# A change to a kernel

A Trainium2 kernel in raw Bass for eight cores. Each change is traced through the code before it is run; then its result is given, and at the end why.

## The inputs

From the reference program:

~~~python
D_MODEL = 1024
BATCH = 1
SEQ = 512
DEPTH = 1
GDN_HEADS = 4
GDN_DK = 64
GDN_DV = 64
GDN_CONV = 4
GDN_CHUNK = 64
MOBA_HEADS = 4
MOBA_HD = 64
MOBA_BLOCK = 256
MOBA_TOPK = 3
MOBA_QCHUNK = 32
MLA_HEADS = 4
MLA_Q_LORA = 192
MLA_KV_LORA = 128
MLA_NOPE = 64
MLA_ROPE = 32
MLA_V = 64
MLA_QBLOCK = 128
ROPE_THETA = 10000.0
S5_GROUP = 16
S5_GROUPS = 16
S5_WIDTH = S5_GROUP * S5_GROUPS
S5_STATE = 64
D_FF = 2816
FFN_CONV = 3
EPS = 1e-6
GDN_W = GDN_HEADS * GDN_DV
MOBA_W = MOBA_HEADS * MOBA_HD
MLA_W = MLA_HEADS * MLA_V
D_MIX = GDN_W + MOBA_W + MLA_W + S5_WIDTH
SPLITS = (GDN_HEADS * GDN_DK, GDN_HEADS * GDN_DK, GDN_W, GDN_W, GDN_HEADS, GDN_HEADS,
          MOBA_W, MOBA_W, MOBA_W,
          MLA_Q_LORA, MLA_KV_LORA, MLA_ROPE,
          S5_WIDTH)
N_IN = sum(SPLITS)
kernel_name = 'hymba_style_hybrid_trunk'
~~~

The reference program's inputs, by name, type and shape, before any split over the cores:

~~~text
x: float32 [1, 512, 1024]
norm1_g: float32 [1, 1024]
w_in: float32 [1, 1024, 2408]
gdn_conv_w: float32 [1, 4, 768]
gdn_a_log: float32 [1, 4]
gdn_dt_bias: float32 [1, 4]
gdn_norm_g: float32 [1, 64]
mla_q_norm_g: float32 [1, 192]
mla_w_uq: float32 [1, 192, 384]
mla_kv_norm_g: float32 [1, 128]
mla_w_ukv: float32 [1, 128, 512]
s5_lam_re: float32 [1, 16, 64]
s5_lam_im: float32 [1, 16, 64]
s5_b_re: float32 [1, 16, 64, 16]
s5_b_im: float32 [1, 16, 64, 16]
s5_c_re: float32 [1, 16, 16, 64]
s5_c_im: float32 [1, 16, 16, 64]
s5_d: float32 [1, 16, 16]
s5_log_dt: float32 [1, 16]
s5_glu_w: float32 [1, 256, 256]
s5_glu_b: float32 [1, 256]
w_out: float32 [1, 1024, 1024]
norm2_g: float32 [1, 1024]
ffn_w_up: float32 [1, 1024, 5632]
ffn_conv_w: float32 [1, 3, 5632]
ffn_w_down: float32 [1, 2816, 1024]
final_norm_g: float32 [1024]
~~~

## The kernel

This version passes the check below. Parts that the changes do not touch are left out, as marked.

~~~python
import math
from contextlib import ExitStack
import numpy as np
# ... lines 4 to 17 stand in the diff
HALO = 2
WIN = OWN + HALO
W0 = L - WIN
PAD = WIN
D = 1024
KD = D // P
H = 4
HD = 64
PAIRS = H // 2
CH = 64
NCH = L // CH
QC = 2
QT = QC * CH
# ... lines 31 to 35 left out
ST = G * NS // P
PROBS = 3
BLK = 4
DFF = 2816
JF = DFF // P
UPG = JF // 2
# ... lines 42 to 57 left out
CO, _at = {}, 0
for _n, _w in CONSTS:
    CO[_n] = _at
    _at += _w
CONST_COLS = _at
# ... lines 63 to 69 left out
UNIT = 4 * D
IN_UNITS = 6
U_TOK, U_LATE = 2, 5
U_OUT0 = IN_UNITS
U_UP0 = U_OUT0 + 2
# ... lines 75 to 83 stand in the diff
    def put(name, a):
        c[:a.shape[0], CO[name]:CO[name] + a.shape[1]] = a
    r = np.arange(P)
    j, i = r[:, None] % CH, np.arange(CH)[None, :]
    put("ident", np.eye(P, dtype=np.float32))
# ... lines 89 to 108 left out
    put("ropec", np.tile(np.concatenate([cos, cos]), (4, 1)))
# ... lines 110 to 141 left out
def weight_units(a):
    w_in, u = a["w_in"][0], np.zeros((UNITS, P, UNIT), np.float32)
    def cols(at, n, width=P):
# ... lines 145 to 148 left out
    for at, col, n in ((0, C_KR, 32), (32, C_KR + 16, 16), (48, C_KR, 16), (64, A_A, 4), (96, A_B, 4)):
# ... lines 150 to 170 left out
    up = a["ffn_w_up"][0].reshape(KD, P, 2, UPG, 256)
    u[U_UP0:U_UP0 + UPG] = up.transpose(3, 1, 0, 2, 4).reshape(UPG, P, UNIT)
    down = np.zeros((DPU * (UNITS - U_DOWN0), P, D), np.float32)
# ... lines 174 to 180 left out
def hybrid_core(nc, a):
    ctx = ExitStack()
    with ctx:
        def sb(name, shape, dt=F32):
            return ctx.enter_context(nc.sbuf_tensor(name, shape, dt))
        def sem(name):
            return ctx.enter_context(nc.semaphore(name))
        def sems(name):
            return [sem(f"{name}{p}") for p in range(PAIRS)]
        const = sb("const", [P, CONST_COLS])
# ... lines 191 to 193 left out
        rstd = sb("rstd", [P, L])
        fixed = sb("fixed", [P, 3])
        n1 = sb("n1", [P, KD])
        ones = sb("ones", [P, P])
        ident16 = sb("ident16", [WIN, WIN], BF16)
        mask16 = sb("mask16", [WIN, L], BF16)
        misc = sb("misc", [P, L])
# ... lines 201 to 208 stand in the diff
        GDN = 4 * 2 * L + 3 * L + 2 * 2 * QT
        expg = [sb(f"expg{p}", [P, QT]) for p in range(PAIRS)]
        glast = [sb(f"glast{p}", [P, NCH]) for p in range(PAIRS)]
        onorm = [sb(f"onorm{p}", [P, 2, QC]) for p in range(PAIRS)]
        mok = sb("mok", [P, PAIRS, L])
        moq = sb("moq", [P, PAIRS, WIN])
        mov = sb("mov", [P, BLK, 256])
        utok = sb("utok", [P, BLK, 256])
# ... lines 217 to 223 left out
        S5T = 2 * ST * P
        magz = sb("magz", [P, ST, WIN])
# ... lines 226 to 234 left out
        gate = sb("gate", [P, 2, WIN])
        q96 = sb("q96", [MLA_QK, H, WIN])
        probT = sb("probT", [P, 2, BLK, WIN])
# ... lines 238 to 255 stand in the diff
        for p in range(PAIRS):
            at, b, s = 0, {}, {}
            for n in ("KN", "LT", "KW", "KD"):
                b[n] = gdn[p][:, at:at + 2 * L].rearrange("p (c a i) -> p c a i", c=NCH, a=2)
                at += 2 * L
            for n in ("QD", "ATT"):
                b[n] = gdn[p][:, at:at + 2 * QT].rearrange("p (c a i) -> p c a i", c=QC, a=2)
                at += 2 * QT
            BLOCKED = at
            for n in ("DT", "M1", "U"):
                s[n] = gdn[p][:, at:at + L].rearrange("p (c i) -> p c i", c=NCH)
                at += L
# ... lines 268 to 274 stand in the diff
            stack_of.append(s)
        k0_raw = stack_of[0]["U"].rearrange("p c i -> p (c i)")
        rA, rB = (mov[0:4].rearrange("p b n -> p (b n)")[:, L * n:L * n + L] for n in range(2))
# ... lines 278 to 287 left out
        k96 = late[0:MLA_QK, 0:H * L].rearrange("p (h t) -> p h t", h=H)
        mlav = late[:, H * L:H * L + D].rearrange("p (b n) -> p b n", b=BLK)
# ... lines 290 to 302 stand in the diff
        both_parts = ps[:, 4 * L:8 * L].rearrange("p (h q c a i) -> p h q c a i", h=2, q=PAIRS, c=NCH // 2, a=2)
        beta_k = utok[:].rearrange("p b n -> p (b n)").rearrange("p (c a i) -> p c a i", c=NCH, a=2)
        YT = ps[0:CH, 2 * L:4 * L].rearrange("p (c n) -> p c n", c=NCH)
        WB = ps[:, 2 * L:4 * L]
# ... lines 307 to 313 stand in the diff
        tile_used = [sem(f"tile_used{b}") for b in range(2)]
        act_step, dve_step, pool_step = sem("scalar_step"), sem("vector_step"), sem("pool_step")
        cleared, identity_set, blocks_clear, pad_clear, masks16 = (sem(n) for n in (
            "constants_set", "identity_set", "blocks_cleared", "pad_cleared", "bf16_masks_ready"))
        s_n1, sq_ready, sq_added, gained, raw_used, rms_ps, rstd_ready, h_ready, k0_conv = (sem(n) for n in (
            "gain1_loaded", "squares", "squares_added", "frame_times_gain", "unnormed_used", "square_sums", "rstd_ready",
            "h_ready", "k0_convolved"))
        conv0, silu_done, row_act, row_dve = (sem(n) for n in (
            "conv_first_tap", "silu_done", "rows_by_scalar", "rows_by_vector"))
        qsq, q_ready = sem("q_squares"), sem("q_normed")
        pre_ps, pre_act, pre_dve, late_ps, late_act, late_dve = (sems(n) for n in (
# ... lines 325 to 331 left out
        V_NEW, O_SUMS, O_HALF, O_NORMED, MIXED = range(1, 6)
# ... lines 333 to 343 left out
        (cq_fac, kv_fac, cq_ready, kv_ready, q_copied, krot, kcopy) = (
            sem(n) for n in ("cq_factor", "ckv_factor", "cq_normed", "ckv_normed", "mla_q_copied", "rope_key",
                             "rope_key_copied"))
        sc_ps, sc_max, p_exp, diag_ready, pT_ps, pT_ready, pv_done, attmix = (sem(n) for n in (
            "scores", "scores_max", "prob_exp", "norm_diagonal", "prob_transposed", "probT_ready", "pv_done",
# ... lines 349 to 359 stand in the diff
            return vec[lo:hi, VO[name] + col:VO[name] + col + n]
        ident, istack = C("ident"), C("istack")
        S = lambda k: s5p[:, k, :]
        def blocks(t, c):
            return t[:, c].rearrange("p a i -> p (a i)")
        def flat(t):
            return t.rearrange("p c i -> p (c i)")
        def half(t, e):
            return t[HD * e:HD * e + HD]
        def ps3(b, n=NCH, at=0):
            return bank(b, n * CH, at).rearrange("p (c i) -> p c i", c=n)
        PARTS = {n: 8 for n in ("misc", "k0", "v0", "k1", "v1", "ckv", "mk0", "mk1", "mvA", "mvB", "uA", "uB")}
        PARTS.update(q=2, su=2, zm=4, cq=2)
# ... lines 373 to 382 left out
        slot_of = [u % RING if u < U_UP0 else FFN_SLOTS[(u - U_UP0) % len(FFN_SLOTS)] for u in range(UNITS)]
        turn = [slot_of[:u + 1].count(slot_of[u]) for u in range(UNITS)]
        def loaded(u):
# ... lines 386 to 398 stand in the diff
            out = []
            for name in plan:
                out += [(name.split()[0], int(name.split()[1]))] if " " in name else tile(name)
# ... lines 402 to 406 left out
        def woven(main, fill):
            out, n = [], 0
            for m, step in enumerate(main):
# ... lines 410 to 413 left out
                upto = round(len(fill) * share)
# ... lines 415 to 448 left out
        TN = {n: i for i, n in enumerate(TILES)}
        UNIT_FREE = {0: [done("k1")], 1: [done("ckv")], 2: [done("uB")], 3: [done("su")], 4: [done("zm")],
                     5: [done("mlavB"), (glu_ps, 2)]}
# ... lines 452 to 465 stand in the diff
        wide_free = {}
        last = None
# ... lines 468 to 483 left out
        def _(sp):
# ... lines 485 to 494 left out
            for u in range(1, UNITS):
                for s, n in slot_free(u):
                    sp.wait_ge(s, n)
                if u == U_UP0:
                    sp.wait_ge(krot, 1)
                    sp.dma_start(x2[:], a["window"]).then_inc(s_win, 16)
                pieces = slots[slot_of[u]]
                n = UNIT // len(pieces)
                for i, piece in enumerate(pieces):
                    m = n if u < UNITS - 1 else min(n, D * (JF - DPU * (UNITS - 1 - U_DOWN0)) - n * i)
# ... lines 505 to 515 stand in the diff
            def mm(out, lhsT, rhs, start=True, stop=True):
                return pe.matmul(out, lhsT, rhs, start=start, stop=stop)
            def weights_of(name):
                if name in ("misc", "k0", "v0"):
                    pe.wait_ge(first_loaded[SUB[name][1]], 16)
                elif name in SUB:
                    pe.wait_ge(*loaded(SUB[name][0]))
                elif name in ("mvA", "mvB", "uA", "uB"):
                    pe.wait_ge(*loaded(U_TOK))
            def project(name, i):
# ... lines 526 to 539 left out
                elif name in ("mvA", "mvB", "uA", "uB"):
                    m, k0 = 2 * (name[-1] == "B") + i // 4, 2 * (i % 4)
                    first, col = (P * m, 0) if name[0] == "m" else (P * m - PAD, 256)
# ... lines 543 to 611 left out
            for step, arg in ORDER:
# ... lines 613 to 824 left out
                elif step == "pv":
# ... lines 826 to 839 left out
                    ins.then_inc(pv_done, 1)
            for k in range(KD):
                if k % 4 == 0:
                    pe.wait_ge(x2_ready, k // 4 + 1)
# ... lines 844 to 895 stand in the diff
            def link(ins):
                chain_n[0] += 1
                ins.then_inc(act_step, 1)
                act.wait_ge(act_step, chain_n[0])
# ... lines 900 to 908 left out
            for step, arg in ORDER:
# ... lines 910 to 933 left out
                elif step == "evac":
# ... lines 935 to 939 left out
                        act.wait_ge(*done(name))
# ... lines 941 to 950 stand in the diff
                            act.activation(gq[:, p], bank(b, QT, QW * p + CONV), ACT.Copy,
                                           scale=V("conv", 6 * 3 + p)).then_inc(conv0, 1)
                    elif name == "qss":
                        act.wait_ge(*done(name))
                        link(act.activation(gqs[:].rearrange("p a t -> p (a t)"), bank(b, PAIRS * QT), ACT.Ln,
                                            bias=fixed[:, 0:1]))
                        act.activation(gqs[:].rearrange("p a t -> p (a t)"), gqs[:].rearrange("p a t -> p (a t)"), ACT.Exp,
                                       scale=-0.5, bias=fixed[:, 1:2]).then_inc(free, 1)
# ... lines 959 to 1002 left out
                    elif name in ("mlak0", "mlak1"):
                        for e in range(2):
                            ins = act.activation(k96[0:HD, 2 * int(name[-1]) + e], bank(b)[HD * e:HD * e + HD], ACT.Copy)
                        ins.then_inc(free, 1)
                    elif name in ("mlavA", "mlavB"):
                        m = 2 * (name == "mlavB")
                        act.activation(mlav[:, m:m + 2].rearrange("p m n -> p (m n)"), bank(b), ACT.Copy).then_inc(free, 1)
                elif step == "silu":
# ... lines 1011 to 1013 left out
                    if name == "k0":
# ... lines 1015 to 1021 stand in the diff
                        act.activation(gqs[:].rearrange("p a t -> p (a t)"), t, ACT.Square).then_inc(qsq, 1)
                elif step == "rows" and arg == 0:
                    act.wait_ge(*used("misc"))
                    act.activation(rA, misc[64:68, :], ACT.Identity, bias=V("dtb", lo=64, hi=68)).then_inc(row_act, 1)
                    act.activation(rC, misc[96:100, :], ACT.Tanh, scale=0.5).then_inc(row_act, 1)
# ... lines 1027 to 1031 left out
                    act.activation(rB, rB, ACT.Ln, bias=fixed[0:4, 2:3]).then_inc(row_act, 1)
                elif step == "rows":
                    act.wait_ge(row_dve, 2)
                    act.activation(rB, rows[0:4, :], ACT.Exp).then_inc(row_act, 1)
                    act.activation(rows[96:100, :], rD, ACT.Exp).then_inc(row_act, 1)
                elif step == "gnorm":
                    p = arg
                    t = flat(stack_of[p]["U"])
# ... lines 1040 to 1046 stand in the diff
                elif step == "gates":
                    p = arg
                    b, s = blocks_of[p], stack_of[p]
                    act.wait_ge(pre_ps[p], GAMMA)
                    act.activation(glast[p][:], ps3(6 + p)[:, :, CH - 1], ACT.Exp).then_inc(pre_act[p], 1)
# ... lines 1052 to 1058 stand in the diff
                    act.activation(flat(s["DT"]), flat(s["DT"]), ACT.Exp).then_inc(pre_act[p], 1)
                elif step in ("m1", "yt"):
# ... lines 1061 to 1064 left out
                elif step == "guw":
# ... lines 1066 to 1068 left out
                    act.activation(blocks_of[p]["W"].rearrange("p c a i -> p (c a i)"), WB, ACT.Copy,
                                   scale=-1.0).then_inc(late_act[p], 1)
# ... lines 1071 to 1099 left out
                elif step == "score":
# ... lines 1101 to 1107 left out
                    act.activation(prob[u % PROBS], bank(6 + u % 2)[0:WIN], ACT.Exp, bias=smx[:, 1, u:u + 1], scale=SCALE[m],
                                   accum_out=smx[:, 2, u:u + 1]).then_inc(p_exp, 1)
                elif step == "pt":
                    u = arg
                    if u >= 2:
                        act.wait_ge(pv_done, u - 1)
                    act.wait_ge(pT_ps, u + 1)
                    act.activation(probT[:, u % 2].rearrange("p k q -> p (k q)"), bank(0, BLK * WIN),
                                   ACT.Copy).then_inc(pT_ready, 1)
                elif step == "pv" and arg % 2:
# ... lines 1118 to 1185 stand in the diff
            def link(ins):
                chain_n[0] += 1
                ins.then_inc(dve_step, 1)
                dve.wait_ge(dve_step, chain_n[0])
            def taps(dst, b, at, col, name):
                for tap, back in ((2, 1), (1, 2), (0, 3)):
                    n = dst.shape[1]
                    skip = max(0, back - at)
                    src = k0_raw[:, 0:n - skip] if name == "k0" else bank(b, n - skip, at + skip - back)
                    ins = dve.scalar_tensor_tensor(dst[:, skip:], src,
                                                   V("conv", 6 * tap + col), dst[:, skip:], ALU.mult, ALU.add)
                    if back < 3:
                        link(ins)
                return ins
# ... lines 1200 to 1203 left out
            for step, arg in ORDER:
# ... lines 1205 to 1267 left out
                elif step == "evac":
                    name = arg
                    b, free = tile_bank(name), used(name)[0]
                    if name == "misc":
                        dve.wait_ge(*done(name))
                        dve.wait_ge(rstd_ready, 1)
                        dve.tensor_tensor(misc[:], bank(b), rstd[:], ALU.mult).then_inc(free, 1)
                    elif name == "k0":
                        dve.wait_ge(*done(name))
                        dve.tensor_tensor(k0_raw, bank(b), rstd[:], ALU.mult).then_inc(free, 1)
                        dve.wait_ge(*used(name))
# ... lines 1279 to 1290 stand in the diff
                        for p in range(PAIRS):
                            ins = taps(gq[:, p], b, QW * p + CONV, p, name)
                        ins.then_inc(free, 1)
                    elif name == "qss":
                        dve.wait_ge(*used(name))
                        dve.tensor_tensor(gq[:], gq[:], gqs[:], ALU.mult).then_inc(q_ready, 1)
# ... lines 1297 to 1302 left out
                        dve.tensor_tensor(r1, bank(b, WIN, 2 * WIN), C("ropec", WIN, off=W0), ALU.mult)
# ... lines 1304 to 1308 left out
                        dve.tensor_tensor(ropet[0:32, 0], misc[0:32], C("ropec", hi=32), ALU.mult)
                        link(dve.tensor_tensor(ropet[0:32, 1], misc[32:64], C("ropes", lo=32, hi=64), ALU.mult))
                        dve.tensor_tensor(k96[HD:MLA_QK, 0], ropet[0:32, 0], ropet[0:32, 1], ALU.add).then_inc(krot, 1)
                elif step == "rows" and arg == 0:
# ... lines 1313 to 1321 left out
                    dve.tensor_tensor(rD.rearrange("p (c i) -> p c i", c=NCH),
                                      gam[:, :, CH - 1:CH].broadcast_to([4, NCH, CH]), gam, ALU.subtract).then_inc(row_dve, 1)
                elif step == "rows":
                    dve.wait_ge(row_act, 5)
                    dve.tensor_tensor(rows[64:68, :], rC, rB, ALU.mult).then_inc(row_dve, 1)
                elif step == "gates":
# ... lines 1328 to 1334 stand in the diff
                    link(dve.tensor_tensor(s["DT"], ps3(6 + p), tokc(0, p), ALU.subtract))
                    dve.scalar_tensor_tensor(s["DT"], s["DT"], 0.0, C("dmask").unsqueeze(1).broadcast_to([P, NCH, CH]),
                                             ALU.min, ALU.add).then_inc(pre_dve[p], 1)
                    dve.wait_ge(pre_dve[p], K_NORMED)
                    dve.wait_ge(pre_ps[p], BETA)
# ... lines 1340 to 1346 stand in the diff
                    b, s = blocks_of[p], stack_of[p]
                    dve.wait_ge(pre_ps[p], KK)
                    dve.wait_ge(pre_act[p], DECAY)
# ... lines 1350 to 1353 left out
                    ins.then_inc(pre_dve[p], 1)
# ... lines 1355 to 1370 left out
                    dve.tensor_tensor(stack_of[p]["U"], ps3(4 + p), tokc(1, p), ALU.mult).then_inc(pre_dve[p], 1)
# ... lines 1372 to 1392 left out
                        dve.tensor_copy(s["state"][:, 1], kv).then_inc(state_ready[p], 1)
                    else:
                        dve.wait_ge(state_ready[p], c)
                        dve.scalar_tensor_tensor(s["state"][:, c + 1], s["state"][:, c], glast[p][:, c:c + 1], kv,
                                                 ALU.mult, ALU.add).then_inc(state_ready[p], 1)
# ... lines 1398 to 1476 left out
                elif step == "diag":
                    u = arg
                    dve.wait_ge(p_exp, u + 1)
                    if u >= PROBS:
                        dve.wait_ge(pT_ps, u - PROBS + 1)
# ... lines 1482 to 1546 stand in the diff
            def link(ins):
                chain_n[0] += 1
                ins.then_inc(pool_step, 1)
                pool.wait_ge(pool_step, chain_n[0])
# ... lines 1551 to 1553 left out
            pool.memset(fixed[:, 0:1], EPS).then_inc(cleared, 1)
# ... lines 1555 to 1567 left out
            for step, arg in ORDER:
                if step == "s5tab":
# ... lines 1570 to 1575 left out
                    for l in range(7):
                        n = 1 << l
                        lo, up = slice(P - n, P), slice(P - 2 * n, P - n)
# ... lines 1579 to 1609 left out
                elif step == "gv":
# ... lines 1611 to 1617 stand in the diff
                elif step == "horner":
# ... lines 1619 to 1640 left out
                elif step == "bu" and arg:
# ... lines 1642 to 1652 left out
                    pool.tensor_tensor(rot4[:, 1, :, 0], rot4[:, 1, :, 0], x0[:, 4], ALU.add).then_inc(rot_sum, 1)
                elif step == "scan":
                    pool.wait_ge(unrot, 1)
                    pool.tensor_tensor(prod[:, 0], prod[:, 0], prod[:, 1], ALU.add).then_inc(xs_ready, 1)
                    pool.tensor_tensor(prod[:, 2], prod[:, 2], prod[:, 3], ALU.subtract).then_inc(xs_ready, 1)
                elif step == "evac" and arg == "mlaq":
                    pool.wait_ge(xs_ready, 2)
                    pool.wait_ge(krot, 1)
# ... lines 1661 to 1670 stand in the diff
    from concourse.bass_utils import run_bass_kernel_spmd as _run
    a = {n: _np.asarray(inputs[n]) for n in _INS}
    nc = _bacc.Bacc("TRN2", target_bir_lowering=False, num_devices=1)
    shared = {"weights": weight_units(a), "vectors": vectors(a), "gain": _np.ascontiguousarray(a["final_norm_g"][None, :])}
    x = _np.concatenate([_np.zeros((L - OWN, D), _np.float32), a["x"][0]])
    maps = []
    for core in range(CORES):
# ... lines 1678 to 1685 left out
~~~

## The check

Each version is built for the chip and then run in the instruction-level simulator with its race detector on. The run must end, and the outputs must be finite and agree with the reference within bounds. A version can fail by a data race, a semaphore race, a deadlock, NaN or inf, wrong values, a read of memory that it has not written, or a refusal by the build. The simulator fills memory that was never written with NaN and refuses most reads of bytes that still belong to an earlier tile.

## Change 1, to the kernel above

~~~diff
--- before.py
+++ after.py
@@ -4,14 +4,13 @@
 import concourse.bass as bass
 from concourse import mybir
 F32 = mybir.dt.float32
-F32R = mybir.dt.float32r
 BF16 = mybir.dt.bfloat16
 ALU = mybir.AluOpType
 ACT = mybir.ActivationFunctionType
 AX = mybir.AxisListType
 CORES = 8
 RING = 3
-SPLIT = 5
+FFN_COLS = 66
 P = 128
 L = 512
 OWN = L // CORES
@@ -75,9 +74,7 @@
 U_DOWN0 = U_UP0 + UPG
 DPU = 4
 UNITS = U_DOWN0 + -(-JF // DPU)
-TAIL = 3
 WARM = 3
-QUANTA = DPU * UPG + JF
 WUQ, WUKV, WGLU = 2 * D, 3 * D, 3 * D + 512
 def constants(core):
     c = np.zeros((P, CONST_COLS), np.float32)
@@ -201,8 +198,8 @@
         rows = sb("rows", [P, L])
         tok = sb("tok", [P, NCH, 4, 2])
         aneg = sb("aneg", [P, 1])
-        gk = [sb(f"gk{p}", [P, L]) for p in range(PAIRS)]
-        gv = [sb(f"gv{p}", [P, L]) for p in range(PAIRS)]
+        gkv = sb("gkv", [P, 4, L])
+        gk, gv = ([gkv[:, 2 * j + p, :] for p in range(PAIRS)] for j in range(2))
         gq = sb("gq", [P, PAIRS, QT])
         gqs = sb("gqs", [P, PAIRS, QT])
         gz = sb("gz", [P, PAIRS, WIN])
@@ -238,18 +235,17 @@
         diag = sb("diag", [WIN, PROBS, WIN])
         smx = sb("smx", [WIN, 4, 2 * H])
         mix = sb("mix", [P, KD, WIN])
-        stat = sb("stat", [WIN, 5])
-        with ExitStack() as mixing:
-            gdn = [mixing.enter_context(nc.sbuf_tensor(f"gdn{p}", [P, GDN], F32)) for p in range(PAIRS)]
-            s5buf = mixing.enter_context(nc.sbuf_tensor("s5buf", [P, S5T + 4 * ST * WIN], F32))
-        w_hi = sb("w_hi", [P, SPLIT, D], F32R)
-        w_lo = sb("w_lo", [P, SPLIT, D], F32R)
-        h2_hi = sb("h2_hi", [P, KD, WIN], F32R)
-        h2_lo = sb("h2_lo", [P, KD, WIN], F32R)
-        g_parts = sb("g_parts", [P, JF, 2, OWN], F32R)
-        conv = [sb(f"conv{b}", [P, 4, OWN]) for b in range(2)]
-        upsb = [sb(f"upsb{b}", [WIN, L]) for b in range(2)]
-        g_sb = sb("g_sb", [P, 2, OWN])
+        stat = sb("stat", [P, 6])
+        arena = sb("arena", [P, PAIRS * GDN + S5T + 4 * ST * WIN])
+        gdn = [arena[:, GDN * p:GDN * p + GDN] for p in range(PAIRS)]
+        s5buf = arena[:, PAIRS * GDN:]
+        h2T = mok[:].rearrange("p a t -> p (a t)")[:, 0:KD * FFN_COLS].rearrange("p (k t) -> p k t", k=KD)
+        up_sb = [const[:, CO["ropec"] + 4 * WIN * b:CO["ropec"] + 4 * WIN * b + 4 * WIN].rearrange("p (m t) -> p m t", m=4)
+                 for b in range(2)]
+        conv = [magz[:].rearrange("p s t -> p (s t)")[:, 4 * OWN * b:4 * OWN * b + 4 * OWN].rearrange("p (m t) -> p m t", m=4)
+                for b in range(2)]
+        g_all = gkv[:].rearrange("p j t -> p (j t)")[:, 0:JF * OWN].rearrange("p (j t) -> p j t", j=JF)
+        rstd_row = gate[:, 0, :]
         def frame(k, first=0, n=L):
             return hT[:, k, PAD + first:PAD + first + n]
         blocks_of, stack_of = [], []
@@ -268,7 +264,7 @@
             b["Y"] = b["V"] = b["KN"]
             b["W"] = b["LT"]
             s["X"] = s["DT"]
-            s["state"] = gv[p][:].rearrange("p (c v) -> p c v", c=NCH)
+            s["state"] = gv[p].rearrange("p (c v) -> p c v", c=NCH)
             b["WT"] = gk[p][:, 0:2 * QT].rearrange("p (c a i) -> p c a i", c=QC, a=2)
             s["vnew"] = gk[p][:, 2 * QT:3 * QT].rearrange("p (c v) -> p c v", c=QC)
             blocks_of.append(b)
@@ -290,13 +286,14 @@
         prob = [late[0:WIN, H * L + D + L * b:H * L + D + L * b + L] for b in range(PROBS)]
         ropet = utok[:].rearrange("p b n -> p (b n)").rearrange("p (m t) -> p m t", m=2)
         x2 = utok[0:WIN].rearrange("p b n -> p (b n)")
-        x3 = mok[0:OWN].rearrange("p a t -> p (a t)")
-        junk = mov[0:WIN].rearrange("p b n -> p (b n)")
-        gain = [gv[hf][0:OWN, :] for hf in range(2)]
-        y_sb = [gk[hf][0:OWN, :] for hf in range(2)]
+        junk = mov[:].rearrange("p b n -> p (b n)")
+        gain = rstd
+        y_sb = gkv[:].rearrange("p j t -> p (j t)")[:, JF * OWN:JF * OWN + L]
         slots = [[ring[:, r, :]] for r in range(RING)] + [[late[:, 0:UNIT]], [rot[:], s5w[:, 0:2 * D]]]
-        S_FRAME, S_S5 = RING, RING + 1
-        FFN_SLOTS = [S_S5, U_LATE % RING, U_OUT0 % RING, S_FRAME, (U_OUT0 + 1) % RING]
+        slots += [[arena[:, UNIT * n:UNIT * n + UNIT]] for n in range(4)]
+        S_FRAME, S_S5, S_GDN, S_S5BUF = RING, RING + 1, RING + 2, RING + 5
+        FFN_SLOTS = [S_S5, S_S5BUF, U_LATE % RING, S_GDN, S_GDN + 1, S_GDN + 2, S_FRAME, U_OUT0 % RING,
+                     (U_OUT0 + 1) % RING]
         ps = ctx.enter_context(nc.psum_tensor("ps", [P, 8 * L], F32))
         def bank(b, n=L, at=0):
             return ps[:, b * L + at:b * L + at + n]
@@ -307,7 +304,7 @@
         s_x = [sem(f"frame_loaded{k}") for k in range(KD)]
         s_const, s_vec, s_win, s_gain, s_store = (sem(n) for n in (
             "constants_loaded", "vectors_loaded", "window_loaded", "gain_loaded", "stored"))
-        slot_loaded = [sem(f"weights_loaded{s}") for s in range(RING + 2)]
+        slot_loaded = [sem(f"weights_loaded{s}") for s in range(RING + 6)]
         first_loaded = [sem(f"first_tile_loaded{m}") for m in range(3)]
         tile_done = sem("tile_in_psum")
         side_done, side_used = ({n: sem(f"{n}_{what}") for n in ("qss", "tok")} for what in ("in_psum", "used"))
@@ -349,11 +346,10 @@
             "attention_mixed"))
         out_done, x2_ready, x2_sq, h2_t, h2_act, h2_dve = (sem(n) for n in (
             "out_product", "x2_ready", "x2_squares", "h2_transposed", "h2_by_scalar", "h2_by_vector"))
-        up_copied, up_t, up_tap, up_conv, up_silu, g_ready, first_half, x3_low, x3_ready, x3_sq, y_ready, up_mid, w_used = (
-            sem(n) for n in ("up_copied", "up_transposed", "up_first_tap", "up_conv_done", "up_silu", "g_ready", "first_half",
-                             "x3_low", "x3_ready", "x3_squares", "out_ready", "up_second_tap", "split_weights_used"))
-        hi_ready = [sem(f"high_parts{s}") for s in range(SPLIT)]
-        lo_ready = [sem(f"low_parts{s}") for s in range(SPLIT)]
+        up_done, up_scaled, up_tap, up_mid, up_conv, up_silu, g_ready, row_diag, row_ps, row_ready, down_done = (
+            sem(n) for n in ("up_in_psum", "up_scaled", "up_first_tap", "up_second_tap", "up_conv_done", "up_silu", "g_ready",
+                             "norm_diagonal2", "norm_row_ps", "norm_row_ready", "down_done"))
+        x3_sq, x3_sum, x3_fac, y_ready = (sem(n) for n in ("x3_squares", "x3_sums", "x3_factor", "out_ready"))
         def C(name, w=None, lo=0, hi=P, off=0):
             return const[lo:hi, CO[name] + off:CO[name] + off + (w or dict(CONSTS)[name])]
         def V(name, col=0, n=1, lo=0, hi=P):
@@ -386,13 +382,10 @@
             return slot_loaded[slot_of[u]], 16 * len(slots[slot_of[u]]) * turn[u]
         def slot(u):
             return slots[slot_of[u]][0]
-        def quantum(q):
-            u = U_UP0 + q // DPU
+        def weights_at(u, at, n):
             pieces = slots[slot_of[u]]
-            piece, at = divmod(q % DPU, DPU // len(pieces))
-            return u, pieces[piece][:, D * at:D * at + D]
-        def split(ready, q):
-            return ready[q % SPLIT], q // SPLIT + 1
+            piece, at = divmod(at, UNIT // len(pieces))
+            return pieces[piece][:, at:at + n]
         def tile(name):
             return [("proj", (name, i)) for i in range(PARTS.get(name, 1))] + [("evac", name)]
         def steps(plan):
@@ -452,14 +445,13 @@
         for n in range(2):
             UNIT_FREE[U_OUT0 + n] = [(out_done, max(i + 1 + (i == KD - 1) for i, k in enumerate(OUTS) if k // 4 == n))]
         for u in range(U_UP0, UNITS):
-            q = DPU * (u - U_UP0)
-            UNIT_FREE[u] = [split(lo_ready, n) for n in range(q, min(q + DPU, QUANTA))]
+            UNIT_FREE[u] = [(up_done, u - U_UP0 + 1)] if u < U_DOWN0 else [(down_done, u - U_DOWN0 + 1)]
         def slot_free(u):
             if turn[u] > 1:
                 return UNIT_FREE[max(v for v in range(u) if slot_of[v] == slot_of[u])]
-            return {S_FRAME: [(pv_done, 2 * H)], S_S5: [(y_ps, 1)]}.get(slot_of[u], [])
-        pool_lows = [q for q in range(QUANTA) if (q % 2 == 0 if q < DPU * UPG else q % 4 == 2)]
-        dve_lows = [q for q in range(QUANTA) if q not in pool_lows]
+            first = {S_FRAME: [(pv_done, 2 * H)], S_S5: [(y_ps, 1)], S_S5BUF: [(y_ps, 1)]}
+            first.update({S_GDN + n: [(late_dve[p], MIXED) for p in range(PAIRS)] for n in range(3)})
+            return first.get(slot_of[u], [])
         def head_of(u):
             return u // H, u % H
         SCALE = (HD ** -0.5, MLA_QK ** -0.5)
@@ -505,11 +497,13 @@
                     if m > 0:
                         sp.dma_start(piece[:, 0:m], a["weights"][u][:, n * i:n * i + m]).then_inc(loaded(u)[0], 16)
                 if u == U_UP0 + len(FFN_SLOTS):
+                    sp.wait_ge(kv_ready, 1)
                     for hf in range(2):
-                        sp.dma_start(gain[hf], a["gain"][:, L * hf:L * hf + L].broadcast_to([OWN, L])).then_inc(s_gain, 16)
+                        sp.dma_start(gain[OWN * hf:OWN * hf + OWN, :],
+                                     a["gain"][:, L * hf:L * hf + L].broadcast_to([OWN, L])).then_inc(s_gain, 16)
+            sp.wait_ge(y_ready, 1)
             for hf in range(2):
-                sp.wait_ge(y_ready, hf + 1)
-                sp.dma_start(a["out"][:, L * hf:L * hf + L], y_sb[hf]).then_inc(s_store, 16)
+                sp.dma_start(a["out"][:, L * hf:L * hf + L], y_sb[OWN * hf:OWN * hf + OWN, :]).then_inc(s_store, 16)
             sp.wait_ge(s_store, 32)
         @block.tensor
         def _(pe):
@@ -844,52 +838,39 @@
                 ins = pe.transpose(bank(2 + k // 4, WIN, WIN * (k % 4)), x2[:, P * k:P * k + P], ident[0:WIN, 0:WIN])
                 if k % 4 == 3:
                     ins.then_inc(h2_t, 1)
-            def transposed(g):
-                pe.wait_ge(up_copied, g + 1)
+            pe.wait_ge(h2_act, 1)
+            pe.wait_ge(h2_dve, 1)
+            for g in range(UPG):
+                u = U_UP0 + g
+                pe.wait_ge(*loaded(u))
+                if g == 1:
+                    pe.wait_ge(row_diag, 1)
+                    mm(bank(6, WIN), ones[0:WIN], diag[:, 0]).then_inc(row_ps, 1)
                 if g >= 2:
-                    pe.wait_ge(up_conv, 4 * (g - 1))
+                    pe.wait_ge(up_scaled, g - 1)
                 for m in range(4):
-                    ins = pe.transpose(bank(6 + g % 2, WIN, WIN * m), upsb[g % 2][:, P * m:P * m + P],
-                                       ident[0:WIN, 0:WIN])
-                ins.then_inc(up_t, 1)
-            for g in range(UPG):
-                out = bank(4 + g % 2)[0:WIN]
-                if g >= 2:
-                    pe.wait_ge(up_copied, g - 1)
-                for i in range(DPU):
-                    q = DPU * g + i
-                    pe.wait_ge(*split(lo_ready, q))
-                    for k in (2 * i, 2 * i + 1):
-                        if g == 0 and k % 4 == 0:
-                            pe.wait_ge(h2_act, k // 4 + 1)
-                        cols = slice(L * (k % 2), L * (k % 2) + L)
-                        mm(out, h2_hi[:, k], w_hi[:, q % SPLIT, cols], k == 0, False)
-                        mm(out, h2_hi[:, k], w_lo[:, q % SPLIT, cols], False, False)
-                        if g == 0 and k % 4 == 0:
-                            pe.wait_ge(h2_dve, k // 4 + 1)
-                        ins = mm(out, h2_lo[:, k], w_hi[:, q % SPLIT, cols], False, k == KD - 1)
-                    ins.then_inc(w_used, 1)
-                    if g and i == 1:
-                        transposed(g - 1)
+                    for k in range(KD):
+                        ins = mm(bank(4 + g % 2, FFN_COLS, FFN_COLS * m), weights_at(u, L * k + P * m, P), h2T[:, k],
+                                 k == 0, k == KD - 1)
+                ins.then_inc(up_done, 1)
+            def halves(lhsT, rhs, start, stop):
+                for hf in range(2):
+                    ins = mm(bank(0)[OWN * hf:OWN * hf + OWN], lhsT, rhs[hf], start, stop)
+                return ins
+            halves(C("ident", OWN, hi=WIN, off=HALO), [x2[:, L * hf:L * hf + L] for hf in range(2)], True, False)
+            for j in range(JF):
+                u = U_DOWN0 + j // DPU
+                if j % DPU == 0:
+                    pe.wait_ge(*loaded(u))
+                if j % 2 == 0:
+                    pe.wait_ge(g_ready, j // 2 + 1)
+                ins = halves(g_all[:, j], [weights_at(u, D * (j % DPU) + L * hf, L) for hf in range(2)], False, j == JF - 1)
+                if j % DPU == DPU - 1 or j == JF - 1:
+                    ins.then_inc(down_done, 1)
+            pe.wait_ge(x3_sq, 1)
             for hf in range(2):
-                mm(bank(hf), C("ident", P, hi=WIN, off=HALO), x2[:, L * hf:L * hf + L], True, False)
-            def down(j, hf):
-                s = (DPU * UPG + j) % SPLIT
-                for n, w in enumerate((w_hi, w_lo)):
-                    ins = mm(bank(hf), g_parts[:, j].rearrange("p a t -> p (a t)"), w[:, s, L * hf:L * hf + L],
-                             False, n == 1 and j == JF - 1)
-                return ins
-            for j in range(JF):
-                if j == 2:
-                    transposed(UPG - 1)
-                pe.wait_ge(*split(lo_ready, DPU * UPG + j))
-                pe.wait_ge(g_ready, j // 2 + 1)
-                ins = down(j, 0)
-                if j < JF - TAIL:
-                    down(j, 1).then_inc(w_used, 1)
-            ins.then_inc(first_half, 1)
-            for j in range(JF - TAIL, JF):
-                down(j, 1).then_inc(w_used, 1)
+                ins = mm(bank(1, 1)[OWN * hf:OWN * hf + OWN], istack, stat[:, 2:3])
+            ins.then_inc(x3_sum, 1)
         @block.scalar
         def _(act):
             chain_n = [0]
@@ -941,10 +922,10 @@
                     free = used(name)[0]
                     if name == "k0":
                         act.wait_ge(*used(name))
-                        act.activation(gk[0][:], k0_raw, ACT.Copy, scale=V("conv", 6 * 3 + 2)).then_inc(conv0, 1)
+                        act.activation(gk[0], k0_raw, ACT.Copy, scale=V("conv", 6 * 3 + 2)).then_inc(conv0, 1)
                     elif name in ("v0", "k1", "v1"):
                         p, j = int(name[1]), "qkv".index(name[0])
-                        act.activation((gk if j == 1 else gv)[p][:], bank(b), ACT.Copy,
+                        act.activation((gk if j == 1 else gv)[p], bank(b), ACT.Copy,
                                        scale=V("conv", 6 * 3 + 2 * j + p)).then_inc(conv0, 1)
                     elif name == "q":
                         for p in range(PAIRS):
@@ -1015,7 +996,7 @@
                         act.wait_ge(k0_conv, 1)
                     else:
                         act.wait_ge(*used(name))
-                    t = gq[:].rearrange("p a t -> p (a t)") if name == "q" else (gk if name[0] == "k" else gv)[int(name[1])][:]
+                    t = gq[:].rearrange("p a t -> p (a t)") if name == "q" else (gk if name[0] == "k" else gv)[int(name[1])]
                     act.activation(t, t, ACT.Silu).then_inc(silu_done, 1)
                     if name == "q":
                         act.wait_ge(silu_done, SILU.index("q") + 1)
@@ -1040,7 +1021,7 @@
                     if p:
                         use_ln_exp()
                     act.wait_ge(silu_done, SILU.index(f"k{p}") + 1)
-                    act.activation(t, gk[p][:], ACT.Square).then_inc(pre_act[p], 1)
+                    act.activation(t, gk[p], ACT.Square).then_inc(pre_act[p], 1)
                     act.wait_ge(pre_ps[p], K_SUMS)
                     link(act.activation(t, bank(4 + p), ACT.Ln, bias=fixed[:, 0:1]))
                     act.activation(t, t, ACT.Exp, scale=-0.5).then_inc(pre_act[p], 1)
@@ -1052,7 +1033,7 @@
                     act.activation(expg[p][:], bank(6 + p, QT, L - QT), ACT.Exp).then_inc(pre_act[p], 1)
                     act.wait_ge(pre_dve[p], K_NORMED)
                     act.wait_ge(blocks_clear, 2)
-                    kk = gk[p][:].rearrange("p (c i) -> p c i", c=NCH)
+                    kk = gk[p].rearrange("p (c i) -> p c i", c=NCH)
                     for e in range(2):
                         act.activation(half(b["KN"], e)[:, :, e, :], half(kk, e), ACT.Copy).then_inc(pre_act[p], 1)
                     act.wait_ge(pre_dve[p], DECAY_ARG)
@@ -1118,68 +1099,37 @@
                     pr = arg // 2
                     act.wait_ge(pv_done, arg + 1)
                     act.activation(mix[:, 2 + pr], bank(1, WIN), ACT.Copy).then_inc(attmix, 1)
-            def high(q):
-                u, raw = quantum(q)
-                act.wait_ge(*loaded(u))
-                if q >= SPLIT:
-                    act.wait_ge(w_used, q - SPLIT + 1)
-                act.activation(w_hi[:, q % SPLIT], raw, ACT.Copy).then_inc(split(hi_ready, q)[0], 1)
             for p in range(PAIRS):
                 act.wait_ge(late_dve[p], MIXED)
-            for q in range(SPLIT):
-                high(q)
-            for n in range(2):
-                act.wait_ge(h2_t, n + 1)
-                for k in range(4 * n, 4 * n + 4):
-                    ins = act.activation(h2_hi[:, k], bank(2 + n, WIN, WIN * (k % 4)), ACT.Copy, scale=V("n2", k))
-                ins.then_inc(h2_act, 1)
-            act.activation(junk, x2[:], ACT.Square, accum_out=stat[:, 0:1]).then_inc(x2_sq, 1)
+            act.wait_ge(h2_t, 1)
+            for k in range(4):
+                ins = act.activation(h2T[:, k, 0:WIN], bank(2, WIN, WIN * k), ACT.Copy, scale=V("n2", k))
+            ins.then_inc(h2_act, 1)
+            act.wait_ge(x2_ready, 2)
+            act.activation(junk[0:WIN], x2[:], ACT.Square, accum_out=stat[0:WIN, 0:1]).then_inc(x2_sq, 1)
             act.wait_ge(x2_sq, 1)
-            link(act.activation(stat[:, 1:2], stat[:, 0:1], ACT.Ln, scale=1.0 / D, bias=fixed[0:WIN, 0:1]))
-            link(act.activation(stat[:, 1:2], stat[:, 1:2], ACT.Exp, scale=-0.5))
+            link(act.activation(stat[0:WIN, 1:2], stat[0:WIN, 0:1], ACT.Ln, scale=1.0 / D, bias=fixed[0:WIN, 0:1]))
+            act.activation(stat[0:WIN, 1:2], stat[0:WIN, 1:2], ACT.Exp, scale=-0.5).then_inc(x2_sq, 1)
+            act.wait_ge(row_ps, 1)
+            act.activation(rstd_row, bank(6, WIN), ACT.Copy).then_inc(row_ready, 1)
             act.preload_act_table(ACT.Silu)
             def tile_of(g, m):
                 return m // 2 * JF + 2 * g + m % 2
-            def convolved(g):
-                act.wait_ge(up_t, g + 1)
+            for g in range(UPG):
+                act.wait_ge(up_scaled, g + 1)
                 if g >= 2:
                     act.wait_ge(g_ready, g - 1)
                 for m in range(4):
-                    act.activation(conv[g % 2][:, m], bank(6 + g % 2, OWN, WIN * m + HALO), ACT.Copy,
+                    act.activation(conv[g % 2][:, m], up_sb[g % 2][:, m, HALO:WIN], ACT.Copy,
                                    scale=V("taps", 2 * 2 * JF + tile_of(g, m))).then_inc(up_tap, 1)
-            def gated(g):
                 act.wait_ge(up_conv, 4 * g + 2)
                 act.activation(conv[g % 2][:, 0:2], conv[g % 2][:, 0:2], ACT.Silu).then_inc(up_silu, 1)
-            for g in range(UPG):
-                for q in (DPU * g + SPLIT, DPU * g + SPLIT + 1):
-                    high(q)
-                if g:
-                    convolved(g - 1)
-                high(DPU * g + SPLIT + 2)
-                act.wait_ge(w_used, DPU * g + DPU)
-                if g >= 2:
-                    act.wait_ge(up_t, g - 1)
-                act.activation(upsb[g % 2][:], bank(4 + g % 2)[0:WIN], ACT.Copy, scale=stat[:, 1:2]).then_inc(up_copied, 1)
-                if g:
-                    gated(g - 1)
-                high(DPU * g + SPLIT + 3)
-            for q in range(DPU * UPG + SPLIT, QUANTA):
-                high(q)
-                if q == DPU * UPG + SPLIT + 1:
-                    convolved(UPG - 1)
-                if q == DPU * UPG + SPLIT + 3:
-                    gated(UPG - 1)
             use_ln_exp()
-            for hf, (done_sem, n) in enumerate(((first_half, 1), (w_used, QUANTA))):
-                act.wait_ge(done_sem, n)
-                act.activation(x3[:, L * hf:L * hf + L], bank(hf)[OWN:P], ACT.Copy).then_inc(x3_low, 1)
-            for hf in range(2):
-                act.wait_ge(x3_ready, hf + 1)
-                act.activation(junk[0:OWN, L * hf:L * hf + L], x3[:, L * hf:L * hf + L], ACT.Square,
-                               accum_out=stat[0:OWN, 2 + 2 * hf:3 + 2 * hf]).then_inc(x3_sq, 1)
-            act.wait_ge(x3_ready, 3)
-            link(act.activation(stat[0:OWN, 3:4], stat[0:OWN, 2:3], ACT.Ln, scale=1.0 / D, bias=fixed[0:OWN, 0:1]))
-            act.activation(stat[0:OWN, 3:4], stat[0:OWN, 3:4], ACT.Exp, scale=-0.5).then_inc(x3_sq, 1)
+            act.wait_ge(down_done, UNITS - U_DOWN0)
+            act.activation(junk[:, 0:L], bank(0), ACT.Square, accum_out=stat[:, 2:3]).then_inc(x3_sq, 1)
+            act.wait_ge(x3_sum, 1)
+            link(act.activation(stat[:, 3:4], bank(1, 1), ACT.Ln, scale=1.0 / D, bias=fixed[:, 0:1]))
+            act.activation(stat[:, 3:4], stat[:, 3:4], ACT.Exp, scale=-0.5).then_inc(x3_fac, 1)
         @block.vector
         def _(dve):
             chain_n = [0]
@@ -1279,12 +1229,12 @@
                         dve.wait_ge(s_vec, 16)
                         conv_n += 1
                         dve.wait_ge(conv0, conv_n)
-                        taps(gk[0][:], b, 0, 2, name).then_inc(k0_conv, 1)
+                        taps(gk[0], b, 0, 2, name).then_inc(k0_conv, 1)
                     elif name in ("v0", "k1", "v1"):
                         p, j = int(name[1]), "qkv".index(name[0])
                         conv_n += 1
                         dve.wait_ge(conv0, conv_n)
-                        taps((gk if j == 1 else gv)[p][:], b, 0, 2 * j + p, name).then_inc(free, 1)
+                        taps((gk if j == 1 else gv)[p], b, 0, 2 * j + p, name).then_inc(free, 1)
                     elif name == "q":
                         conv_n += PAIRS
                         dve.wait_ge(conv0, conv_n)
@@ -1328,7 +1278,7 @@
                     p = arg
                     s = stack_of[p]
                     dve.wait_ge(pre_act[p], K_FACTOR)
-                    dve.tensor_tensor(gk[p][:], gk[p][:], flat(s["U"]), ALU.mult).then_inc(pre_dve[p], 1)
+                    dve.tensor_tensor(gk[p], gk[p], flat(s["U"]), ALU.mult).then_inc(pre_dve[p], 1)
                     dve.wait_ge(*used("tok"))
                     dve.wait_ge(pre_ps[p], GAMMA)
                     dve.wait_ge(pre_act[p], G_EXP)
@@ -1340,7 +1290,7 @@
                     if p == 0:
                         dve.wait_ge(row_act, 6)
                         dve.wait_ge(row_dve, 3)
-                    dve.tensor_tensor(beta_k[:, :, 0], gk[p][:].rearrange("p (c i) -> p c i", c=NCH), ps3(4 + p),
+                    dve.tensor_tensor(beta_k[:, :, 0], gk[p].rearrange("p (c i) -> p c i", c=NCH), ps3(4 + p),
                                       ALU.mult).then_inc(pre_dve[p], 1)
                 elif step == "gkk":
                     p = arg
@@ -1482,65 +1432,37 @@
                     link(dve.reciprocal(smx[:, 3, u:u + 1], smx[:, 2, u:u + 1]))
                     dve.tensor_scalar(diag[:, u % PROBS], C("ident", WIN, hi=WIN), smx[:, 3, u:u + 1], None,
                                       ALU.mult).then_inc(diag_ready, 1)
-            low_n = [0]
-            def lows(upto):
-                while low_n[0] < len(dve_lows) and dve_lows[low_n[0]] <= upto:
-                    q = dve_lows[low_n[0]]
-                    dve.wait_ge(*split(hi_ready, q))
-                    dve.tensor_tensor(w_lo[:, q % SPLIT], quantum(q)[1], w_hi[:, q % SPLIT].bitcast(F32),
-                                      ALU.subtract).then_inc(split(lo_ready, q)[0], 1)
-                    low_n[0] += 1
-            lows(SPLIT - 1)
             dve.wait_ge(s_win, 16)
             for hf in range(2):
                 dve.wait_ge(out_done, KD + hf)
                 dve.tensor_tensor(x2[:, L * hf:L * hf + L], x2[:, L * hf:L * hf + L], bank(2 + hf)[0:WIN],
                                   ALU.add).then_inc(x2_ready, 1)
-            for n in range(2):
-                dve.wait_ge(h2_act, n + 1)
-                for k in range(4 * n, 4 * n + 4):
-                    ins = dve.scalar_tensor_tensor(h2_lo[:, k], bank(2 + n, WIN, WIN * (k % 4)), V("n2", k),
-                                                   h2_hi[:, k].bitcast(F32), ALU.mult, ALU.subtract)
-                ins.then_inc(h2_dve, 1)
-            def convolved(g):
+            dve.wait_ge(h2_t, 2)
+            for k in range(4, KD):
+                ins = dve.tensor_scalar(h2T[:, k, 0:WIN], bank(3, WIN, WIN * (k % 4)), V("n2", k), None, ALU.mult)
+            ins.then_inc(h2_dve, 1)
+            dve.wait_ge(x2_sq, 2)
+            dve.tensor_scalar(diag[:, 0], C("ident", WIN, hi=WIN), stat[0:WIN, 1:2], None, ALU.mult).then_inc(row_diag, 1)
+            dve.wait_ge(row_ready, 1)
+            for g in range(UPG):
+                dve.wait_ge(up_done, g + 1)
+                up = bank(4 + g % 2, 4 * FFN_COLS).rearrange("p (m t) -> p m t", m=4)[:, :, 0:WIN]
+                dve.tensor_tensor(up_sb[g % 2], up, rstd_row.unsqueeze(1).broadcast_to([P, 4, WIN]),
+                                  ALU.mult).then_inc(up_scaled, 1)
                 for tap, tap_sem, out_sem in ((1, up_tap, up_mid), (0, up_mid, up_conv)):
                     for m in range(4):
                         dve.wait_ge(tap_sem, 4 * g + (4 if tap else m + 1))
                         t = conv[g % 2][:, m]
-                        dve.scalar_tensor_tensor(t, bank(6 + g % 2, OWN, WIN * m + tap),
+                        dve.scalar_tensor_tensor(t, up_sb[g % 2][:, m, tap:tap + OWN],
                                                  V("taps", 2 * JF * tap + m // 2 * JF + 2 * g + m % 2), t, ALU.mult,
                                                  ALU.add).then_inc(out_sem, 1)
-            def gated(g):
                 dve.wait_ge(up_conv, 4 * g + 4)
                 dve.wait_ge(up_silu, g + 1)
-                link(dve.tensor_tensor(g_sb[:], conv[g % 2][:, 0:2], conv[g % 2][:, 2:4], ALU.mult))
-                parts = g_parts[:, 2 * g:2 * g + 2]
-                link(dve.tensor_copy(parts[:, :, 0], g_sb[:]))
-                dve.tensor_tensor(parts[:, :, 1], g_sb[:], parts[:, :, 0].bitcast(F32), ALU.subtract).then_inc(g_ready, 1)
-                dve.wait_ge(g_ready, g + 1)
-            for g in range(UPG):
-                lows(DPU * g + SPLIT)
-                if g:
-                    convolved(g - 1)
-                lows(DPU * g + SPLIT + 2)
-                if g:
-                    gated(g - 1)
-            lows(DPU * UPG + SPLIT + 1)
-            convolved(UPG - 1)
-            lows(DPU * UPG + SPLIT + 3)
-            gated(UPG - 1)
-            lows(QUANTA - 1)
-            for hf in range(2):
-                dve.wait_ge(x3_low, hf + 1)
-                dve.tensor_tensor(x3[:, L * hf:L * hf + L], x3[:, L * hf:L * hf + L], bank(hf)[0:OWN],
-                                  ALU.add).then_inc(x3_ready, 1)
-            dve.wait_ge(x3_sq, 2)
-            dve.tensor_tensor(stat[0:OWN, 2:3], stat[0:OWN, 2:3], stat[0:OWN, 4:5], ALU.add).then_inc(x3_ready, 1)
+                dve.tensor_tensor(g_all[:, 2 * g:2 * g + 2], conv[g % 2][:, 0:2], conv[g % 2][:, 2:4],
+                                  ALU.mult).then_inc(g_ready, 1)
             dve.wait_ge(s_gain, 32)
-            dve.wait_ge(x3_sq, 3)
-            for hf in range(2):
-                dve.scalar_tensor_tensor(y_sb[hf], x3[:, L * hf:L * hf + L], stat[0:OWN, 3:4],
-                                         gain[hf], ALU.mult, ALU.mult).then_inc(y_ready, 1)
+            dve.wait_ge(x3_fac, 1)
+            dve.scalar_tensor_tensor(y_sb, bank(0), stat[:, 3:4], gain[:], ALU.mult, ALU.mult).then_inc(y_ready, 1)
         @block.gpsimd
         def _(pool):
             chain_n = [0]
@@ -1611,7 +1533,7 @@
                     p = arg
                     pool.wait_ge(pre_ps[p], KQ)
                     pool.wait_ge(silu_done, SILU.index(f"v{p}") + 1)
-                    vv = gv[p][:].rearrange("p (c i) -> p c i", c=NCH)
+                    vv = gv[p].rearrange("p (c i) -> p c i", c=NCH)
                     for e in range(2):
                         copy(half(blocks_of[p]["V"], e)[:, :, e, :], half(vv, e)).then_inc(vbd_ready[p], 1)
                         pool.wait_ge(vbd_ready[p], e + 1)
@@ -1661,10 +1583,6 @@
                     for h in range(1, H):
                         copy(k96[HD:MLA_QK, h], k96[HD:MLA_QK, 0]).then_inc(kcopy, 1)
                         pool.wait_ge(kcopy, h)
-            for q in pool_lows:
-                pool.wait_ge(*split(hi_ready, q))
-                pool.tensor_tensor(w_lo[:, q % SPLIT], quantum(q)[1], w_hi[:, q % SPLIT].bitcast(F32),
-                                   ALU.subtract).then_inc(split(lo_ready, q)[0], 1)
 def kernel(**inputs):
     import numpy as _np
     import concourse.bacc as _bacc
~~~

### Trace

1. Hunks in order.
 - Constants: `F32R`, `SPLIT`, `TAIL`, `QUANTA` go; `FFN_COLS = 66` arrives.
 - Buffers: `gkv` [128,4,512] replaces four `gk`/`gv` tensors; `stat` becomes [128,6]; one `arena` replaces `gdn0`, `gdn1`, `s5buf` and the split buffers. `h2T` lies in `mok`, `up_sb` in `const`, `conv` in `magz`, `g_all` and `y_sb` in `gkv`, `rstd_row` in `gate`, `gain` in `rstd`.
 - Slots: four arena slots, new `FFN_SLOTS`, `slot_loaded` of `RING + 6`.
 - Semaphores: the split ones go; `up_done`, `up_scaled`, `row_*`, `down_done`, `x3_*` arrive.
 - `weights_at`, `UNIT_FREE`, `slot_free`; the SP gain load and stores.
 - PE: up products give transposed tiles in banks 4/5, norm row in bank 6, down product in bank 0, sum in bank 1.
 - ACT, DVE: new FFN streams. Pool: its low-part loop goes. The rest drops `[:]`.

2. Sizes. `OWN` = 64, `WIN` = 66, `ST` = 16·64/128 = 8 if `G` and `NS` are the reference's 16 and 64. `GDN` = 4096 + 1536 + 512 = 6144, so two take 12288 columns. `S5T` = 2048 and 4·8·66 = 2112, so `s5buf` has 4160 and `arena` 16448. Four slots of 4096 end at 16384. Slots 5 to 7 exactly cover the two GDN parts; slot 8 starts at 12288, exactly `s5buf`. The arena equals the old mixing buffers, and the overlaid split buffers (about 63 KB) are gone, so SBUF does not grow apart from `stat`. The semaphore count falls.

3. Aliases. `h2T`: 8·66 = 528 of `mok`'s 1024. `conv`: 512 of `magz`'s 528. `g_all`: 22·64 = 1408 of 2048; `y_sb` at 1408..1920, disjoint. `up_sb`: 2·264 = 528 columns from `CO["ropec"]`, while a table over `L` tokens is 512 wide. Do the 16 extra columns hit a constant still needed? `ident` and `istack` are read later. The order in `CONSTS` is left out; `put` writes `ident` first and `ropec` well after. Nothing printed places `ident` or `istack` behind `ropec`. This stays a residual risk.

4. Slot schedule. Units 8..16 take slots 4, 8, 2, 5, 6, 7, 3, 0, 1; units 17..24 repeat 4, 8, 2, 5, 6, 7, 3, 0. `UPG` = 11, `U_DOWN0` = 19, `UNITS` = 25. Unit 17 waits for `up_done` 1 and unit 24 for unit 15's `up_done` 8, so no reuse needs a down unit. Unit 8 has two pieces, hence `loaded` = 32; unit 17 gives 64, and its increments start only after PE passed 32. Unit 10 follows unit 5 with `done("mlavB")` and `(glu_ps, 2)`; units 15 and 16 follow `out_done`. SP never waits on something requiring a later load: `up_done` 1 needs unit 8, `up_done` 2 needs unit 9.

5. First loads into the arena. Slots 5..7 wait `late_dve[p]` at `MIXED` for both heads' pairs, so slot 6, straddling them, is covered. Slot 8 waits `(y_ps, 1)`. Can something still read `s5buf` then? Pool writes `prod` and raises `xs_ready`, which the Pool code waits on as well. The consuming PE lines are omitted, but `(y_ps, 1)` is also the release for `rot` and `s5w` in slot 4. No printed line reads `s5buf` after it.

6. `weights_at`. Up unit layout is [KD,2,256], so tile m of k starts at 512k + 128m. With two pieces the boundary is 2048 = 512·4, so no 128-column read crosses it. Down rows are 1024 per j, read in 512s: no crossing. Unit 24 loads `min(4096, 1024·2)` = 2048 columns, enough for j = 20, 21.

7. h2. DVE adds into `x2`; PE waits `x2_ready` 1 before bank 2 and 2 before bank 3. ACT reads bank 2 after `h2_t` 1 and writes k 0..3; DVE reads bank 3 after `h2_t` 2 and writes k 4..7. Different banks, so no collision. PE waits `h2_act` 1 and `h2_dve` 1, each attached to the last of four on a queue the Trainium skill's PSUM page calls strict FIFO. Old readers of `mok` on PE precede the transposes in program order, and MATMULs complete in order.

8. Up product. Output [128,66] at 66m, at most 264 of 512 columns. Four groups share a bank; does the `start` of m = 1 spoil m = 0? It clears bits, not data, and group m = 0 has finished, as the PSUM page describes. Nothing adds to it again. g = 2 waits `up_scaled` 1, so bank 4 is read out; g = 10 waits 9, bank 4 from g = 8.

9. Norm row. ACT gives `stat[0:66,1]`, `x2_sq` 2; DVE builds `diag[:, 0]`; PE at g = 1 waits `row_diag` 1 and multiplies `ones[0:66]` [66,128] by [66,66] into bank 6. ACT copies to `rstd_row`, DVE waits `row_ready`. Does DVE's wait before g = 0 close a cycle? PE reaches g = 1 with no `up_scaled` wait (only from g = 2). No cycle. `diag` slot 0 was last read by PE before `out_done`, which DVE waited on. The fill value of `ones` is not printed; 1.0 is what its name says.

10. Conv loop, g = 0. DVE scales, `up_scaled` 1; ACT writes four taps, `up_tap` 4; DVE waits 4, then `up_mid` m+1, then `up_conv`. ACT waits `up_conv` 2, exactly m = 0, 1, and applies Silu; DVE waits 4 and `up_silu` 1. DVE reading its own `up_sb` without a direct wait? `up_tap` descends from `up_scaled`, so the write has completed. g = 2 overwrites `up_sb[0]` after `up_tap` 4 was seen at g = 0; ACT overwrites `conv[0]` after `g_ready` 1. g = 10: `up_tap` 44, `up_conv` 42 and 44, consistent. The slices 2:66, 1:65, 0:64 are the three taps. The multiply takes one PSUM input and one SBUF input; legal.

11. `g_all[:, 2g:2g+2]` overwrites `gk0`, `gk1` and part of `gv0`. Their PE users (`WT`, `vnew`, `state`) precede `out_done`, and the DVE write comes after it.

12. Down product. `halves` writes partitions 0..63 and 64..127 of bank 0, M = 64, each started by the `ident` product; the quadrants differ, so each `start` clears only its own bits. Column starts 0 and 64 are legal. The `ident` slice at offset 2 selects rows 2..65 of `x2`, the owned ones. PE waits `g_ready` j//2+1, up to 11. `down_done` rises at j = 3, 7, 11, 15, 19, 21: six, and ACT waits 25 − 19 = 6.

13. Tail. ACT squares bank 0 into `stat[:,2]`, all 128 rows; PE folds with `istack` into both halves of bank 1; ACT forms the factor with a `link`; DVE reads bank 0 after `x3_fac`, so never beside ACT. `istack`'s contents are omitted; its use needs a stack of two identities of width 64, which the `j`, `i` grids with `% CH` suit.

14. Gain. The DMA into `rstd` comes at u = 17, after the wait for `up_done` 1 and `kv_ready`. PE's `up_done` follows `h2_act` and `h2_dve`, hence earlier ACT and DVE reads of `rstd`. DVE waits `s_gain` 32. SP waits `y_ready` 1, then stores both halves from partitions 0 and 64. Does any removed wait leave an orphan? The removed Pool loop and split semaphores have no remaining printed reader.

15. No fault was met. The riskiest new access is the early load of slot 8 into `s5buf`, closed by `S_S5BUF: [(y_ps, 1)]`; next is the 16-column spill past `ropec`, where the deciding table is not printed. The forecast is a pass.

Verdict before the run: it passes the check (chance of passing: 80 in 100).

### Result

The version passed the check. It also gave the right result on a Trainium2 chip.

## Why change 1 passed

A near version failed with a data race:

~~~text
RaceCondition: Single-core race (core 0)
READ(utok) without proper synchronization with prior op WRITE(utok) which is DVE instruction #243, but this READ is only synchronized with DVE instructions through #242.
Prior Instruction I-2539 : DVE TensorTensor wait:S[out_product]>=9 out=[dt.float32@utok_set+512:[[1024, 66], [1, 512]]] in=[dt.float32@utok_set+512:[[1024, 66], [1, 512]], dt.float32@ps_set+1536:[[4096, 66], [1, 512]]] op=AluOpType.add  update:S[x2_ready]++1
[cut]
~~~

From that version to this one:

~~~diff
--- before.py
+++ after.py
@@ -1106,4 +1106,5 @@
                 ins = act.activation(h2T[:, k, 0:WIN], bank(2, WIN, WIN * k), ACT.Copy, scale=V("n2", k))
             ins.then_inc(h2_act, 1)
+            act.wait_ge(x2_ready, 2)
             act.activation(junk[0:WIN], x2[:], ACT.Square, accum_out=stat[0:WIN, 0:1]).then_inc(x2_sq, 1)
             act.wait_ge(x2_sq, 1)
~~~

The access that decides is the square over all of `x2`: `act.activation(junk[0:WIN], x2[:], ACT.Square, accum_out=stat[0:WIN, 0:1])`. It reads both halves, which DVE writes in two adds, each raising `x2_ready`.

Without the added line, the only ACT wait before it that orders either add is `h2_t` 1. PE raises that after transposing k = 0..3, and PE asked only `x2_ready` 1 for those, the first half. In the replaced code ACT waited for `h2_t` up to 2 before the square, so both halves were ordered through PE. The change gives k = 4..7 to DVE and so drops the wait on `h2_t` 2 from ACT. `act.wait_ge(x2_ready, 2)` takes over that order.

The near version lacks that one line. Its message names the second add: I-2539, DVE instruction #243, waiting `out_product` >= 9 (`KD + 1`), writing columns from 512, raising `x2_ready`; the read is synchronized only through #242. The reading instruction is cut off, but the square is the only printed read of the second half of `x2` that stands behind no wait on `x2_ready` 2 in the near version: PE waits for 2 before it transposes k = 4, and its later reads of `x2` follow on the same queue. Adding that wait before the square is the only difference, and the version with it passed.

The rule comes from the message and the code: a read on another engine needs a wait that covers every write of its range.

The trace in hindsight. The forecast was right, but the deciding access was hardly examined. Step 7 follows `x2_ready` for PE only, and step 9 says "ACT gives `stat[0:66,1]`, `x2_sq` 2" without asking what orders the square's read of `x2`. Step 15 calls slot 8 "the riskiest new access"; the near version shows a real race at the square. Step 7's "`h2_act` 1 and `h2_dve` 1", step 4's 32 and 64, and step 12's six recount correctly. Steps 3, 5, 9 and 13 rested on left-out lines (`CONSTS`, the readers of `s5buf`, the fill of `ones`, the contents of `istack`). The pass settles these for this run, and the chip run also gave the right result.

To carry over. When a change splits one engine's work with another and a semaphore wait leaves with the moved half, check every later read on the first engine that relied on that wait, especially one spanning the whole buffer.
